# A change to a kernel

A Trainium2 kernel in Tile. Each change is traced through the code before it is run; then its result is given, and at the end why.

## The inputs

From the reference program:

~~~python
D_MODEL = 1024
BATCH = 1
SEQ = 256
DEPTH = 2
N_EVEN = (DEPTH + 1) // 2
N_ODD = DEPTH // 2
GLA_HEADS = 4
GLA_DK = 64
GLA_DV = 128
GLA_GATE_RANK = 16
GLA_GATE_TAU = 16.0
GLA_CHUNK = 64
DSA_HEADS = 4
DSA_HEAD_DIM = 128
IDX_HEADS = 8
IDX_DIM = 64
DSA_TOPK = 256
POOL_WINDOWS = (2, 4, 8, 16)
POOL_GROUPS = 4
POOL_CH = 128
SB_HEADS = 4
SB_HEAD_DIM = 128
BLOCK_Q = 128
ROPE_THETA = 10000.0
NORM_EPS = 1e-6
D_FF = ((8 * D_MODEL + 3 * 256 - 1) // (3 * 256)) * 256
AB_SPLITS = (GLA_HEADS * GLA_DK, GLA_HEADS * GLA_DK, GLA_HEADS * GLA_DV, GLA_GATE_RANK,
             GLA_HEADS * GLA_DV,
             DSA_HEADS * DSA_HEAD_DIM, DSA_HEADS * DSA_HEAD_DIM, DSA_HEADS * DSA_HEAD_DIM,
             IDX_HEADS * IDX_DIM, IDX_DIM, IDX_HEADS)
AB_IN = sum(AB_SPLITS)
D_MIX_AB = GLA_HEADS * GLA_DV + DSA_HEADS * DSA_HEAD_DIM
CD_SPLITS = (POOL_GROUPS * POOL_CH, SB_HEADS * SB_HEAD_DIM, SB_HEADS * SB_HEAD_DIM,
             SB_HEADS * SB_HEAD_DIM)
def setup_inputs(seed=0):
    out = dict(first_inputs(seed))
    for name, value in second_inputs(seed + 1).items():
        if name != "x":
            out[name + "_2"] = value
    return out
def setup_inputs(seed=0):
    import zlib
    import numpy as np
    out = dict(_drawn_inputs(seed))
    spreads = {}
    factors = {'gla_gate_b': 8.0,
     'dsa_q_norm': 5.413,
     'dsa_k_norm': 6.76,
     'sb_q_norm': 5.036,
     'sb_k_norm': 4.875,
     'lambda_q1_2': 6.035,
     'lambda_k1_2': 5.227,
     'lambda_q2_2': 2.91,
     'attn_subln_g_2': 4.968,
     'ffn_norm_g_2': 4.506,
     'final_norm_g_2': 2.716}
    for name, (base, spread) in spreads.items():
        noise = np.random.default_rng([zlib.crc32(name.encode()), seed]).standard_normal(out[name].shape)
        drawn = base * np.exp(spread * noise) if base else spread * noise
        out[name] = __import__('jax').numpy.asarray(drawn.astype(out[name].dtype))
    for name, factor in factors.items():
        out[name] = (out[name] * factor).astype(out[name].dtype)
    return out
~~~

## The kernel

This version passes the check below. Parts that the changes do not touch are left out, as marked.

~~~python
from contextlib import ExitStack, contextmanager
import numpy as np
import concourse.bass as bass
import concourse.tile as tile
from concourse import mybir
from concourse._compat import with_exitstack
F32 = mybir.dt.float32
F32R = mybir.dt.float32r
I32 = mybir.dt.int32
AF = mybir.ActivationFunctionType
ALU = mybir.AluOpType
AX = mybir.AxisListType
PSUM = bass.MemoryType.PSUM
P = 128
D = 1024
KD = 8
S = 256
DFF = 2816
KF = DFF // P
NEXP = 16
CAP = 34
NM = 16
L2 = S + NM
# ... lines 24 to 27 left out
def _constants():
# ... lines 29 to 53 left out
    for which, names in enumerate((("ident", "lt", "ones", "rot", "iota1", "sel4"),
# ... lines 55 to 59 left out
        arrs.append(np.concatenate([np.asarray(parts[n], np.float32) for n in names], axis=1))
# ... lines 61 to 64 left out
    t = np.arange(S)
    band = np.zeros((4, S, S), np.float32)
# ... lines 67 to 80 left out
NROW = 768
def _pack(v):
# ... lines 83 to 97 left out
    rows = [a["gla_out_norm"][0], a["dsa_q_norm"][0], a["dsa_k_norm"][0], a["attn_subln_g_2"][0],
            a["lambda_q1_2"][0], a["lambda_k1_2"][0], a["lambda_q2_2"][0], a["lambda_k2_2"][0]]
    out["rows"] = np.concatenate([x.reshape(-1) for x in rows])
    out["ada0"] = a["ada_w"][0, :, :5120].reshape(KD, P, 5, 2, 512).transpose(2, 3, 1, 0, 4)
# ... lines 102 to 109 left out
    out["gate"] = np.concatenate([a["gla_gate_up"][0], a["gla_gate_b"]], axis=0)
# ... lines 111 to 124 left out
    out["cst"], out["cst1"], out["rope2"], out["band"] = CONST[0], CONST[1], ROPE2, BAND
    return {n: np.ascontiguousarray(x) for n, x in out.items()}
@with_exitstack
def tile_kernel(ctx: ExitStack, tc: tile.TileContext, A: dict, out: bass.AP, dbg=None):
    nc = tc.nc
    dbg = dbg or {}
    def dump(name, ap):
        if name in dbg:
            nc.gpsimd.dma_start(dbg[name], ap)
    def pool(name, bufs=1, **kw):
        return tc.tile_pool(name=name, bufs=bufs, reuse_waits="tile", **kw)
    con = ctx.enter_context(tc.tile_pool(name="con", bufs=1))
    small = ctx.enter_context(tc.tile_pool(name="small", bufs=4))
    xT = con.tile([P, KD, L2], F32, name="xT")
# ... lines 139 to 144 left out
    csts = [cst0, None]
    def C(n):
        which, o, w = COFF[n]
        return csts[which][:, o:o + w]
# ... lines 149 to 155 left out
    def rstd_of(ss, n, width, gain=None, parts=P):
        m = small.tile([P, 8], F32, name="rs_m")
        nc.vector.tensor_scalar(m[:parts, :n], ss, 1.0 / width, EPS, op0=ALU.mult, op1=ALU.add)
# ... lines 159 to 164 left out
    def squares(ps, sqp, ntok, col=0, first=True, tag="nt", bufs=5, atag="sqa", abufs=1):
        c0 = NM if ntok == 2 else 0
        acc = sqp.tile([P, L2 - c0], F32, name="sqa", tag=atag, bufs=abufs)
        sqs = [acc]
        def mm(t, start, stop):
            for i, (t0, n) in enumerate(TOK[:ntok]):
                nc.tensor.matmul(ps[:n, col + i:col + i + 1], t[:, t0 - c0:t0 - c0 + n], C("ones")[:, 0:1],
                                 start=start and i == 0, stop=stop, skip_group_check=True)
        def f(d):
            if d:
                sqs.append(sqp.tile([P, L2 - c0], F32, name="sq", tag=tag, bufs=bufs))
            nc.scalar.activation(sqs[d], xT[:, d, c0:], AF.Square)
            if 2 <= d < KD - 1:
                nc.vector.tensor_tensor(acc, acc, sqs[d - 1], ALU.add)
            if d == KD - 1:
                mm(acc, first, False)
                mm(sqs[d - 1], False, False)
                mm(sqs[d], False, True)
        return f
    def rstd_tok(ps, ntok, col=0):
        m = small.tile([P, 8], F32, name="rs_m")
        r = small.tile([P, 8], F32, name="rs_rt", bufs=2)
        if ntok == 3:
            nc.vector.memset(m[:, 2:3], 1.0)
            nc.vector.tensor_scalar(m[:NM, 2:3], ps[:NM, col + 2:col + 3], 1.0 / D, EPS, op0=ALU.mult, op1=ALU.add)
        nc.vector.tensor_scalar(m[:, :2], ps[:, col:col + 2], 1.0 / D, EPS, op0=ALU.mult, op1=ALU.add)
        nc.gpsimd.tensor_tensor(r[:, :ntok], m[:, :ntok], mhalf[:, :ntok], ALU.pow)
        return r
    def rstd_rows(r, R, ntok, pin=False):
        for i, (t0, n) in enumerate(TOK[:ntok]):
            m = nc.tensor.matmul(R[:, t0:t0 + n], r[:n, i:i + 1].to_broadcast([n, P]), ident[:n, :n], start=True,
                                 stop=True)
            if pin and i == 0:
                tc.keep_in_program_order(m)
    @contextmanager
    def behind(instrs):
        with ExitStack() as g:
            for ins in instrs or ():
                g.enter_context(tc.issue_after(ins))
            yield
    class Weights:
        def __init__(self, plan, load, wsp, ahead=2, depth=3):
            self.plan, self.load, self.wsp, self.ahead, self.depth = list(plan), load, wsp, ahead, depth
            self.raws, self.cur, self.q = [], [], []
            self.n, self.pend, self.bg, self.gate, self.hold, self.last = 0, [], [], None, False, None
        def fill(self):
            while self.plan and len(self.raws) < self.depth - 1:
                src, width = self.plan.pop(0)
                raw = self.load(src)
                self.raws.append([raw[:, o:o + width] for o in range(0, raw.shape[1], width)])
        def more(self):
            if not self.cur:
                self.fill()
                if not self.raws:
                    return False
                self.cur = self.raws.pop(0)
                self.fill()
            raw = self.cur.pop(0)
            n = raw.shape[1]
            hi = self.wsp.tile([P, 1024], F32R, name="whi")
            lo = self.wsp.tile([P, 1024], F32R, name="wlo")
            with behind(self.gate):
                a = nc.scalar.copy(hi[:, :n], raw)
                b = nc.vector.tensor_tensor(lo[:, :n], raw, hi[:, :n].bitcast(F32), ALU.subtract)
            self.gate, self.last = None, (a.ins, b.ins)
            self.q.append((hi[:, :n], lo[:, :n]))
            return True
        def later(self, fn, d=1):
            self.pend.append((self.n + d, fn))
# ... lines 234 to 248 left out
        def next(self):
            while len(self.q) < self.ahead + 1 and self.more():
# ... lines 251 to 253 left out
    def mm3(ps, xh, xl, wh, wl, first, last, **kw):
        nc.tensor.matmul(ps, xh, wh, start=first, stop=False, **kw)
        nc.tensor.matmul(ps, xh, wl, start=False, stop=False, **kw)
        nc.tensor.matmul(ps, xl, wh, start=False, stop=last, **kw)
    def mm3w(ps, xh, xl, wh, wl, first, last, **kw):
        nc.tensor.matmul(ps, wh, xh, start=first, stop=False, **kw)
        nc.tensor.matmul(ps, wh, xl, start=False, stop=False, **kw)
        nc.tensor.matmul(ps, wl, xh, start=False, stop=last, **kw)
    def run_block1():
        with ExitStack() as b1:
            adap = b1.enter_context(pool("adap", 2))
            hp = b1.enter_context(pool("hp", 1))
            rawp = b1.enter_context(pool("rawp", 5))
            b1p = b1.enter_context(pool("b1p", 1))
            psm = b1.enter_context(pool("psm", 4, space=PSUM))
            pst = b1.enter_context(pool("pst", 2, space=PSUM))
            psa = b1.enter_context(pool("psa", 2, space=PSUM))
            csts[1] = b1p.tile([P, CONST[1].shape[1]], F32, name="cst1")
            def load_raw(src):
                t = rawp.tile([P, 2048], F32, name="raw")
                v = t[:, :src.shape[1] * src.shape[2]]
                nc.sync.dma_start(v.rearrange("p (a b) -> p a b", a=src.shape[1]), src)
                return v
            TS = [slice(tt * P, (tt + 1) * P) for tt in range(2)]
            XC = slice(NM, L2)
            posi = b1p.tile([P, 2], I32, name="posi")
            rows = b1p.tile([P, NROW], F32, name="rows")
            gup = b1p.tile([17, S], F32, name="gup")
# ... lines 282 to 291 stand in the diff
            def halves(src):
                return [(src[:, k:k + 4], 1024) for k in (0, 4)]
            def pairs(src, n):
                return [(src[:, k:k + 2], 1024) for k in range(0, n, 2)]
            plan = [(A["abs"][:, k:k + 4], 688) for k in (0, 4)] + halves(A["abw"][0]) + [(A["abk"], 1024)]
            for i in range(1, 6):
                plan += halves(A["abw"][i])
            plan += pairs(A["abo"], KD)
            def ffn_plan(layer):
                return [c for j in range(DFF // 256) for c in halves(A["w1"][layer, j])] + pairs(A["w2"][layer], KF)
            plan += ffn_plan(0)
            for i in range(4):
                plan += halves(A["cdw"][i])
            plan += pairs(A["cdo"], KD) + ffn_plan(1) + [(A["win2"][0][:, :4], 1024)]
            W = Weights(plan, load_raw, wsp, depth=5)
            later = W.later
            def linear(hh, hl, width, evac):
                ps = [psm.tile([P, 512], F32, name="mm") for _ in range(2)]
                nk = 4 if width == 256 else 2
                for pc in range(KD // nk):
                    wh, wl = W.next()
                    for tt in range(2):
                        for q in range(nk):
                            k = pc * nk + q
                            sl = slice(q * width, (q + 1) * width)
                            mm3(ps[tt][:, :width], hh[:, k, TS[tt]], hl[:, k, TS[tt]], wh[:, sl], wl[:, sl],
# ... lines 318 to 320 left out
            def linear_out(act, nk, g, ntok):
                ps = [psm.tile([P, 2, S], F32, name="mm") for _ in range(4)]
# ... lines 323 to 328 left out
                for k in range(nk - 2):
                    W.hold = k >= nk - 8
                    it = [(k, *W.next())]
                    for d in range(KD):
                        run(it, d)
                it = [(k, *W.next()) for k in range(nk - 2, nk)]
                st = psa.tile([P, 512], F32, name="ps_st", tag="sa")
                sq = squares(st, b1p, ntok)
                for d in range(KD):
                    run(it, d)
                    nc.vector.scalar_tensor_tensor(xT[:, d, XC], ps[d // 2][:, d % 2], g[:, d:d + 1], xT[:, d, XC],
                                                   op0=ALU.mult, op1=ALU.add)
                    sq(d)
                return st
            csil = b1p.tile([P, KD], F32, name="csil")
            nc.scalar.activation(csil, V("c"), AF.Silu)
            crep = b1p.tile([P, KD, 32], F32, name="crep")
            nc.vector.tensor_copy(crep, csil[:, :, None].to_broadcast([P, KD, 32]))
            mod = {}
            def ada_cols(layer, part, pc):
                t = mod[layer, part] = b1p.tile([P, KD], F32, name=f"mod{layer}{part}")
                bias = V(f"ab{layer}")[:, part * 8:part * 8 + 8]
                nc.vector.tensor_tensor(t, pc, bias, ALU.add)
                if part in (1, 4):
                    w = V(f"{'mn' if part == 1 else 'fn'}{layer}")
                    nc.vector.scalar_tensor_tensor(t, t, 1.0, w, op0=ALU.add, op1=ALU.mult)
            def ada_half(pc, half, raws):
# ... lines 356 to 360 left out
                sa = b1p.tile([P, 512], F32, name="ada_sb", tag="ada_acc")
                nc.scalar.copy(sa, pa)
                for q in range(4):
                    nc.tensor.matmul(pc[:, half * 4 + q:half * 4 + q + 1], sa[:, q * P:(q + 1) * P],
                                     C("sel4"), start=True, stop=True)
            def ada_first(part, raws, between=None):
                pc = psa.tile([P, 512], F32, name="ps_ac", tag="sa")
                for half in range(2):
                    ada_half(pc, half, raws[half * 2:half * 2 + 2])
                    if half == 0 and between is not None:
                        between()
                ada_cols(0, part, pc[:, :8])
            def ada_pe(part):
                raws = []
                def load(half):
                    for k in (0, 4):
                        t = adap.tile([P, 2048], F32, name="raw_a")
                        nc.sync.dma_start(t.rearrange("p (a b) -> p a b", a=4), A["ada0"][part, half][:, k:k + 4])
                        raws.append(t)
                box = []
                def step(half):
                    if half == 0:
                        box.append(b1p.tile([P, KD], F32, name="ada_sums"))
                    pc = pst.tile([P, 512], F32, name="tr")
                    ada_half(pc, 0, raws[half * 2:half * 2 + 2])
                    nc.vector.tensor_copy(box[0][:, half * 4:half * 4 + 4], pc[:, :4])
                    if half == 0:
# ... lines 388 to 394 left out
            def ada_load():
                if ada_src:
                    l, p_, c = ada_src.pop(0)
                    t = adap.tile([P, 2048], F32, name="raw_a")
                    nc.sync.dma_start(t.rearrange("p (a b) -> p a b", a=2), A["ada"][l, p_, c])
                    ada_raw.append(t)
            def ada_step(layer, part, k, box):
                def f():
                    if k == 0:
                        box.append(b1p.tile([P, D], F32, name="ada_acc"))
# ... lines 405 to 408 left out
                    else:
                        nc.vector.scalar_tensor_tensor(acc, w, csil[:, k:k + 1], acc, op0=ALU.mult, op1=ALU.add)
# ... lines 411 to 422 left out
            W.bg += [None] * 7
            for p_ in (2, 3, 4):
                W.bg += ada_pe(p_)
            W.bg += [ada_load, ada_load]
            for l_, p_ in ada_parts:
                box = []
                for k in range(KD):
                    W.bg += [ada_step(l_, p_, k, box)] + [None] * (k in (1, 4, 7))
                W.bg.append(ada_sum(l_, p_, box))
            def need(layer, part):
                while (layer, part) not in mod:
                    W.background()
                return mod[layer, part]
            def norm_apply(R, layer, which, pre=None):
                a, b = need(layer, 1 if which == 0 else 4), need(layer, 0 if which == 0 else 3)
                hh = hp.tile([P, KD, S], F32R, name="hT_hi")
                hl = hp.tile([P, KD, S], F32R, name="hT_lo")
                for k in range(KD):
                    t = b1p.tile([P, S], F32, name="nt", bufs=5)
                    nc.vector.scalar_tensor_tensor(t, xT[:, k, XC], a[:, k:k + 1], R[:, XC], op0=ALU.mult, op1=ALU.mult)
                    i1 = nc.scalar.activation(hh[:, k], t, AF.Identity, bias=b[:, k:k + 1])
                    i2 = nc.vector.scalar_tensor_tensor(hl[:, k], t, b[:, k:k + 1], hh[:, k].bitcast(F32), op0=ALU.add,
                                                        op1=ALU.subtract)
                    if k == 1:
                        W.gate, W.hold = (i1.ins, i2.ins), False
                return hh, hl
            def norm_rows(st):
                r = rstd_tok(st, 2)
                R = psa.tile([P, 512], F32, name="ps_R", tag="sa")
                rstd_rows(r, R, 2)
                return R
            def half_mix(p, tags):
                return [p.tile([P, 4, S], F32R, name=f"mix_{t}", tag=t) for t in tags]
            def to_mixT(m, tt, src):
# ... lines 457 to 463 left out
                nc.vector.tensor_tensor(ml[:, :, TS[tt]], tr3, dst.bitcast(F32), ALU.subtract)
            def ffn(layer, st, ntok):
                R = norm_rows(st)
                hh, hl = norm_apply(R, layer, 1)
                with ExitStack() as fx:
                    gp = fx.enter_context(pool("gp", 1))
                    gh = gp.tile([P, KF, S], F32R, name="gT_hi")
                    gl = gp.tile([P, KF, S], F32R, name="gT_lo")
                    for j in range(DFF // 256):
                        ps = [psm.tile([P, 512], F32, name="mm") for _ in range(2)]
                        for pc in range(4):
                            wh, wl = W.next()
                            for ft in range(2):
                                for q in range(2):
                                    k = pc * 2 + q
                                    for u in range(2):
                                        sl = slice(q * 512 + u * 256 + ft * P, q * 512 + u * 256 + (ft + 1) * P)
                                        mm3w(ps[ft][:, u * 256:(u + 1) * 256], hh[:, k], hl[:, k], wh[:, sl], wl[:, sl],
                                             k == 0 and u == 0, k == KD - 1, skip_group_check=True)
                        for ft in range(2):
                            f = 2 * j + ft
                            sg = gp.tile([P, 256], F32, name="sg", bufs=2)
                            nc.scalar.activation(sg, ps[ft][:, :256], AF.Silu)
                            nc.vector.tensor_tensor(sg, ps[ft][:, 256:], sg, ALU.mult)
                            nc.scalar.copy(gh[:, f], sg)
                            nc.vector.tensor_tensor(gl[:, f], sg, gh[:, f].bitcast(F32), ALU.subtract)
                    return linear_out(lambda k: (gh[:, k], gl[:, k]), KF, need(layer, 5), ntok)
            def head_rstd(ps):
                ss = small.tile([P, 4], F32, name="hss")
                jk = b1p.tile([P, P], F32, name="junk")
                for h in range(4):
                    nc.scalar.activation(jk, ps[:, h * P:(h + 1) * P], AF.Square, accum_out=ss[:, h:h + 1])
                return rstd_of(ss, 4, 128)
            def ab_mixer(mx):
                mp = mx.enter_context(pool("mp", 1))
                tp = mx.enter_context(pool("tp", 2))
                posf = mp.tile([P, 2], F32, name="posf")
                nc.vector.tensor_copy(posf, posi)
                ang = mp.tile([P, 2, 64], F32, name="ang")
                for tt in range(2):
                    nc.vector.tensor_scalar(ang[:, tt], C("invf"), posf[:, tt:tt + 1], None, op0=ALU.mult)
                kk = mp.tile([P, 2, 64], F32, name="kk")
                nc.vector.tensor_scalar(kk, ang, 0.15915494309189535, 12582912.0, op0=ALU.mult, op1=ALU.add)
                nc.vector.tensor_scalar(kk, kk, -12582912.0, None, op0=ALU.add)
                c1, c2 = 6.28125, 0.0019350051879882812
                c3 = 6.283185307179586 - c1 - c2
                for cc in (c1, c2, c3):
                    nc.vector.scalar_tensor_tensor(ang, kk, -cc, ang, op0=ALU.mult, op1=ALU.add)
                nc.vector.tensor_scalar(ang, ang, 3.1415925, -3.1415925, op0=ALU.min, op1=ALU.max)
                sin = mp.tile([P, 2, 64], F32, name="sin")
                cos = mp.tile([P, 2, 64], F32, name="cos")
                nc.scalar.activation(sin, ang, AF.Sin)
                nc.scalar.activation(cos, ang, AF.Sin, scale=0.5)
                nc.vector.tensor_tensor(cos, cos, cos, ALU.mult)
                nc.vector.tensor_scalar(cos, cos, -2.0, 1.0, op0=ALU.mult, op1=ALU.add)
                tabs = {}
                ci = mp.tile([P, 2, 32], F32, name="ci")
                si = mp.tile([P, 2, 2, 32], F32, name="si")
                bias = mp.tile([P, P], F32, name="cbias")
                def tables():
                    for n in ("dq", "dk"):
                        w = row(n)
                        tcs = mp.tile([P, 2, 2, 64], F32, name=f"tc_{n}")
                        tsn = mp.tile([P, 2, 2, 64], F32, name=f"ts_{n}")
                        for h in range(2):
                            wh = w[:, None, h * 64:(h + 1) * 64].to_broadcast([P, 2, 64])
                            nc.vector.tensor_tensor(tcs[:, :, h], cos, wh, ALU.mult)
                            nc.vector.tensor_tensor(tsn[:, :, 1 - h], sin, wh, ALU.mult)
                        nc.vector.tensor_scalar(tsn[:, :, 0], tsn[:, :, 0], -1.0, None, op0=ALU.mult)
                        tabs[n] = (tcs, tsn)
                ev = cos.rearrange("p t (i two) -> p t i two", two=2)[:, :, :, 0]
                es = sin.rearrange("p t (i two) -> p t i two", two=2)[:, :, :, 0]
                nc.vector.tensor_copy(ci, ev)
                nc.vector.tensor_scalar(si[:, :, 0], es, -1.0, None, op0=ALU.mult)
# ... lines 538 to 567 stand in the diff
                glT = mp.tile([32, S], F32, name="glT")
                gq = mp.tile([P, 2, S], F32, name="gq", tag="at")
                nc.gpsimd.memset(glT, 1.0)
                def ev_small(tt, ps):
                    nc.vector.tensor_scalar(iw[:, tt], ps[:, 64:72], (8 ** -0.5) * (64 ** -0.5), None, op0=ALU.mult)
                    gl_ = tp.tile([P, 16], F32, name="gl_")
                    nc.vector.tensor_copy(gl_, ps[:, 72:88])
                    nc.scalar.mul(gq[:, tt], ps[:, 88:344], 0.125)
                    ik2 = tp.tile([P, 2, 2, 32], F32, name="ik2")
                    m2 = tp.tile([P, 2, 32], F32, name="ikm")
                    pv = ps[:, :64].rearrange("p (h i) -> p h i", h=2)
                    nc.vector.tensor_tensor(ik2[:, 0], pv, ci[:, tt, None, :].to_broadcast([P, 2, 32]), ALU.mult)
                    for h in range(2):
                        nc.vector.tensor_tensor(m2[:, h], pv[:, 1 - h], si[:, tt, h], ALU.mult)
                    nc.vector.tensor_tensor(ik2[:, 0], ik2[:, 0], m2, ALU.add)
                    nc.vector.tensor_copy(ik2[:, 1], ik2[:, 0])
                    def t():
# ... lines 585 to 601 left out
                iqT = mp.tile([P, 4, S], F32, name="iqT")
# ... lines 603 to 605 left out
                ga = mp.tile([P, 2, S], F32, name="ga")
                dec = mp.tile([P, 2, 4], F32, name="dec")
                ee = mp.tile([P, 2, 2, S], F32, name="ee")
                ee2 = mp.tile([P, 2, 2, S], F32, name="ee2")
                e1, e2, e3, e4 = ee[:, 0], ee[:, 1], ee2[:, 0], ee2[:, 1]
                def decay1():
                    pz = psa.tile([P, 512], F32, name="ps_z", tag="sa")
                    for tt in range(2):
                        nc.tensor.matmul(pz[:, tt * 256:(tt + 1) * 256], glT[:17, TS[tt]], gup, start=True, stop=True)
                    ab_ = t5("ab_")
                    nc.scalar.activation(ab_, pz, AF.Abs)
                    nc.scalar.activation(ab_, ab_, AF.Exp, scale=-1.0)
                    nc.scalar.activation(ab_, ab_, AF.Ln, bias=1.0)
                    nc.vector.scalar_tensor_tensor(ga.rearrange("p a b -> p (a b)"), pz, 0.0, ab_, op0=ALU.min,
                                                   op1=ALU.subtract)
                    later(lambda: decay2(0), 2)
                def decay2(tt):
                    pb = psa.tile([P, 512], F32, name="ps_b", tag="sa")
                    nc.tensor.matmul(pb[:, :256], C("gb"), ga[:, tt], start=True, stop=True)
                    nc.tensor.matmul(pb[:, 256:], C("gm"), ga[:, tt], start=True, stop=True)
                    pl = psa.tile([P, 512], F32, name="ps_l", tag="sa")
# ... lines 627 to 632 left out
                    nc.scalar.activation(e2[:, tt], pb[:, 256:], AF.Exp, scale=-1.0)
# ... lines 634 to 638 left out
                linear(hh, hl, 344, ev_small)
                later(tables)
                vg = mp.tile([P, 2, 512], F32, name="vg")
                linear(hh, hl, 512, lambda tt, ps: nc.scalar.copy(vg[:, tt], ps))
                qkaT = mp.tile([P, 2, 2, S], F32, name="qkaT")
                qaT, kaT = qkaT[:, 0], qkaT[:, 1]
                qkd = mp.tile([P, 2, 2, S], F32, name="qkd")
# ... lines 646 to 668 left out
                def gla_state(cn=0):
                    tt, b0 = cn // 2, (cn % 2) * 64
                    pk = psa.tile([P, 512], F32, name="ps_kv", tag="sa")
# ... lines 672 to 676 left out
                    for s2 in range(2):
# ... lines 678 to 681 left out
                        for pr_ in range(2):
                            nc.vector.scalar_tensor_tensor(gst[cn + 1][hs, pr_, s2], gst[cn][hs, pr_, s2],
                                                           dec[hs, pr_, cn:cn + 1], pk[hs, pr_ * P:(pr_ + 1) * P],
                                                           op0=ALU.mult, op1=ALU.add)
# ... lines 686 to 690 left out
                def gla_at(tt):
# ... lines 692 to 694 left out
                    for s2 in range(2):
                        hs = slice(s2 * 64, (s2 + 1) * 64)
                        pa = psa.tile([P, 512], F32, name="ps_at", tag="sa")
# ... lines 698 to 700 left out
                        nc.vector.copy_predicated(at4[:, :, s2], C("gb").bitcast(I32)[:, None, :].to_broadcast([P, 2, P]),
# ... lines 702 to 705 left out
                def gla_out(tt, at):
                    po = psa.tile([P, 512], F32, name="ps_og", tag="sa")
# ... lines 708 to 729 left out
                linear(hh, hl, 256, ev_gqk)
                def ev_iq(tt, ps):
# ... lines 732 to 735 left out
                    nc.vector.tensor_tensor(m1, v, ci[:, tt, None, None, :].to_broadcast([P, 8, 2, 32]), ALU.mult)
                    for h in range(2):
                        nc.vector.tensor_tensor(m2[:, :, h], v[:, :, 1 - h],
                                                si[:, tt, h, None, :].to_broadcast([P, 8, 32]), ALU.mult)
                    nc.vector.tensor_tensor(m1_, m1_, m2_, ALU.add)
                    transpose_to(iqT[:, :, TS[tt]], m1_, then=(lambda: later(lambda: indexer(0))) if tt else None)
                def ev_qk(n, dst):
                    def f(tt, ps):
# ... lines 744 to 756 left out
                        nc.vector.tensor_tensor(m1, v, tcs[:, tt, None].to_broadcast([P, 4, 2, 64]), ALU.mult)
                        for h in range(2):
                            nc.vector.tensor_tensor(m2[:, :, h], v[:, :, 1 - h],
                                                    tsn[:, tt, None, h].to_broadcast([P, 4, 64]), ALU.mult)
                        nc.vector.tensor_tensor(m1_, m1_, m2_, ALU.add)
                        last = n == "dk" and tt == 1
                        transpose_to(dst[:, :, TS[tt]], m1_, then=(lambda: later(lambda: dsa(0))) if last else None)
                    return f
                scs = [mp.tile([P, (tt + 1) * P], F32, name=f"sc{tt}") for tt in range(2)]
                def indexer(step):
# ... lines 767 to 770 left out
                    pr = [psa.tile([P, 512], F32, name="ps_rel", tag="sa") for _ in range(2)]
# ... lines 772 to 774 left out
                    for s2 in range(2):
                        h = hp_ * 2 + s2
                        rl = tp.tile([P, S], F32, name="rl")
# ... lines 778 to 780 left out
                        else:
                            nc.vector.scalar_tensor_tensor(sc, rl[:, :n], iw[:, tt, h:h + 1], sc,
                                                           op0=ALU.mult, op1=ALU.add)
                    if step < 7:
                        later(lambda: indexer(step + 1))
                    if hp_ == 3:
                        nc.vector.tensor_tensor(sc[:, tt * P:n], sc[:, tt * P:n], bias, ALU.add)
                        later(lambda: top(tt, 0))
                def top(tt, rnd):
# ... lines 790 to 799 left out
                    nc.vector.tensor_tensor(sc[:, tt * P:n], sc[:, tt * P:n], bias, ALU.min)
# ... lines 801 to 803 left out
                def dsa(u):
# ... lines 805 to 808 left out
                    lg = tp.tile([P, S], F32, name="lg")
                    nc.vector.scalar_tensor_tensor(lg[:, :n], pl[:, :n], rq[:, tt, h:h + 1], scs[tt],
                                                   op0=ALU.mult, op1=ALU.add)
                    nc.vector.tensor_reduce(mx_[:, u:u + 1], lg[:, :n], axis=AX.X, op=ALU.max, negate=True)
                    nc.scalar.activation(lg[:, :n], lg[:, :n], AF.Exp, bias=mx_[:, u:u + 1],
# ... lines 814 to 826 left out
                def dsa_pv(tt):
                    po = psa.tile([P, 512], F32, name="ps_o", tag="sa")
# ... lines 829 to 835 left out
                    nc.vector.tensor_tensor(od.rearrange("p (h d) -> p h d", h=4),
                                            po.rearrange("p (h d) -> p h d", h=4),
                                            rc[:, :, None].to_broadcast([P, 4, P]), ALU.mult)
                    dump(f"odsa{tt}", od)
                    later(lambda: to_mixT(m_dsa, tt, od))
                linear(hh, hl, 512, ev_iq)
                qT = mp.tile([P, 4, S], F32, name="qT", tag="ee")
                linear(hh, hl, 512, ev_qk("dq", qT))
                kT = mp.tile([P, 4, S], F32, name="kT", tag="gst")
                linear(hh, hl, 512, ev_qk("dk", kT))
# ... lines 846 to 851 left out
                linear(hh, hl, 512, ev_gr)
                vd = mp.tile([P, 2, 512], F32, name="vd", tag="qkaT")
                linear(hh, hl, 512, lambda tt, ps: nc.scalar.copy(vd[:, tt], ps))
                m_dsa = half_mix(hp, ("hT_hi", "hT_lo"))
                W.flush()
# ... lines 857 to 859 left out
            def cd_mixer(mx, st):
                R = norm_rows(st)
                hh, hl = norm_apply(R, 1, 0)
                dump("h1", hh.bitcast(F32))
                mp = mx.enter_context(pool("mp1", 1))
                tp = mx.enter_context(pool("tp1", 2))
                qT = mp.tile([P, 4, S], F32, name="qT1")
                kT = mp.tile([P, 4, S], F32, name="kT1")
                band = mp.tile([P, 4, 384], F32, name="band")
                pw = mp.tile([P, 4, P], F32, name="poolw")
                nc.gpsimd.dma_start(band.rearrange("p a b -> p (a b)"), A["band"])
                nc.gpsimd.dma_start(pw, A["poolw"])
# ... lines 872 to 895 left out
                ltb = C("lt")[:, None, :].to_broadcast([P, 4, P])
# ... lines 897 to 899 left out
                def stick_z(h0):
                    for h in (h0, h0 + 1):
                        pz = psa.tile([P, 512], F32, name="ps_z1", tag="sa")
# ... lines 903 to 905 left out
                    later(lambda: stick_z(2) if h0 == 0 else stick_l())
                def stick_l():
                    nc.scalar.activation(l, z, AF.Abs)
                    nc.scalar.activation(l, l, AF.Exp, scale=-1.0)
                    nc.scalar.activation(l, l, AF.Ln, bias=1.0)
                    later(stick_sp)
                def stick_sp():
                    nc.vector.scalar_tensor_tensor(sp, z, 0.0, l, op0=ALU.max, op1=ALU.add)
                    diag(sp, nc.vector)
                    later(lambda: stick_f(0), 2)
                def stick_f(h0):
                    if h0 == 0:
                        nc.vector.scalar_tensor_tensor(z, z, 0.0, l, op0=ALU.min, op1=ALU.subtract)
                    for h in (h0, h0 + 1):
                        pf = psa.tile([P, 512], F32, name="ps_f1", tag="sa")
# ... lines 921 to 923 left out
                        nc.vector.tensor_tensor(z[:, h], z[:, h], pf[:, :384], ALU.subtract)
                    nc.scalar.activation(l[:, h0:h0 + 2], z[:, h0:h0 + 2], AF.Exp)
                    if h0 == 0:
# ... lines 927 to 931 left out
                linear(hh, hl, 512, ev(qT, V("sbq"), 128 ** -0.5))
                linear(hh, hl, 512, ev(kT, V("sbk"), None))
                m_pool = half_mix(mp, ("mp_hi", "mp_lo"))
                def pool_g(g):
# ... lines 936 to 941 left out
                    def f():
# ... lines 943 to 947 left out
                        nc.vector.tensor_tensor(m_pool[1][:, g], yy, m_pool[0][:, g].bitcast(F32), ALU.subtract)
# ... lines 949 to 955 left out
                linear(hh, hl, 512, ev_u)
                linear(hh, hl, 512, lambda tt, ps: nc.scalar.copy(vs[:, tt], ps))
                m_sb = half_mix(hp, ("hT_hi", "hT_lo"))
                W.flush()
                for tt in range(2):
                    po = psa.tile([P, 512], F32, name="ps_o1", tag="sa")
# ... lines 962 to 968 left out
                    dump(f"osb{tt}", ob)
                    later(lambda tt=tt, ob=ob: to_mixT(m_sb, tt, ob))
                return lambda k: [t[:, k % 4] for t in (m_pool if k < 4 else m_sb)]
            with ExitStack() as mx:
                mix = ab_mixer(mx)
                st = linear_out(mix, KD, need(0, 2), 2)
            dump("xm0", xT[:, :, XC])
            st = ffn(0, st, 2)
            dump("xf0", xT[:, :, XC])
            nc.sync.dma_start(wr, A["router"])
            nc.sync.dma_start(rope, A["rope2"])
            lm = row("lam").rearrange("p (a b c) -> p a b c", a=2, b=2)
            lv = b1p.tile([P, 2, 64], F32, name="lv")
            ls = b1p.tile([P, 2], F32, name="ls")
            nc.vector.tensor_tensor(lv, lm[:, :, 0], lm[:, :, 1], ALU.mult)
            nc.vector.tensor_reduce(ls, lv, axis=AX.X, op=ALU.add)
            tc.keep_in_program_order(nc.scalar.activation(ls, ls, AF.Exp))
            nc.scalar.copy(subln, row("subln"))
            nc.vector.tensor_tensor(nlam, ls[:, 1:2], ls[:, 0:1], ALU.subtract)
            nc.vector.tensor_scalar(nlam, nlam, -LAM_INIT, None, op0=ALU.add)
            with ExitStack() as mx:
                mix = cd_mixer(mx, st)
                st = linear_out(mix, KD, need(1, 2), 2)
            dump("xm1", xT[:, :, XC])
            st = ffn(1, st, 3)
            dump("xf1", xT[:, :, XC])
            return rstd_tok(st, 3), W.q
# ... lines 996 to 998 left out
    with ExitStack() as late:
        rawp = late.enter_context(pool("rawp2", NSLOT))
        rawx = late.enter_context(pool("rawx", 1))
        psm = late.enter_context(pool("psm2", 4, space=PSUM))
        pst = late.enter_context(pool("pst2", 1, space=PSUM))
        pso = late.enter_context(pool("pso2", 1, space=PSUM))
        psa = late.enter_context(pool("psa2", 2, space=PSUM))
        def load_raw(src, p=rawp, tag="raw2"):
            t = p.tile([P, 4096], F32, name="raw2", tag=tag)
            if len(src.shape) == 4:
                v = t.rearrange("p (a b c) -> p a b c", a=src.shape[1], b=src.shape[2])
            else:
                t = t[:, :src.shape[1] * src.shape[2]]
                v = t.rearrange("p (a b) -> p a b", a=src.shape[1])
            nc.sync.dma_start(v, src)
            return t
        ps_l = [None]
        def run_mixer2():
            with ExitStack() as b2:
                mp = b2.enter_context(pool("mp2", 1))
                tp = b2.enter_context(pool("tp2", 2))
                W = Weights([(A["win2"][0][:, 4:], 1024)] + [(A["win2"][i], 1024) for i in (1, 2, 3, 5, 4)]
                            + [(A["wout2"][i], 1024) for i in range(2)], load_raw, wsp, ahead=2, depth=NSLOT + 1)
                W.q = list(head)
                later = W.later
                W.fill()
                R = psa.tile([P, 512], F32, name="ps_R", tag="sa")
                rstd_rows(r_x2, R, 3)
                hx = rawx.tile([P, 2, KD, L2], F32R, name="h2T", tag="x0")
                hh, hl = hx[:, 0], hx[:, 1]
                for k in range(KD):
                    t = tp.tile([P, L2], F32, name="ta", bufs=4)
                    nc.vector.scalar_tensor_tensor(t, xT[:, k], V("mn2")[:, k:k + 1], R[:, :L2], op0=ALU.mult,
                                                   op1=ALU.mult)
                    i1 = nc.scalar.copy(hh[:, k], t)
                    i2 = nc.vector.tensor_tensor(hl[:, k], t, hh[:, k].bitcast(F32), ALU.subtract)
                    if k == 1:
                        W.gate = (i1.ins, i2.ins)
                dump("hn2", hh.bitcast(F32))
                def in_proj(evac):
                    ps = [psm.tile([P, 512], F32, name="mm") for _ in range(4)]
                    for pc in range(4):
                        wh, wl = W.next()
                        for b in range(4):
                            for q in range(2):
                                k = pc * 2 + q
                                sl = slice(q * 512 + b * P, q * 512 + (b + 1) * P)
                                mm3w(ps[b][:, :L2], hh[:, k], hl[:, k], wh[:, sl], wl[:, sl], k == 0, k == KD - 1)
# ... lines 1047 to 1055 left out
                def ev_rope(dst, last):
                    def f(b, ps):
                        t = dst[:, b]
                        nc.scalar.copy(t, ps)
                        def g():
                            pr = psa.tile([P, 512], F32, name="ps_rot", tag="sa")
# ... lines 1062 to 1065 left out
                            nc.vector.tensor_tensor(t, t, m, ALU.add)
# ... lines 1067 to 1082 left out
                def att(u):
# ... lines 1084 to 1091 left out
                    for j in range(2):
                        ss = psa.tile([P, 512], F32, name="ps_s2", tag="sa")
# ... lines 1094 to 1099 left out
                        nc.scalar.activation(e[j], ss[:, :L2], AF.Exp, scale=0.125, bias=mx_[:, j:j + 1],
# ... lines 1101 to 1110 left out
                    nc.vector.scalar_tensor_tensor(e[0], e[1], rc_[:, 1:2], e[0], op0=ALU.mult, op1=ALU.add)
# ... lines 1112 to 1136 left out
                def att_n(i, po, t0, n):
# ... lines 1138 to 1154 left out
                    def g():
# ... lines 1156 to 1162 left out
                        nc.vector.tensor_tensor(mal[:, :, t0:t0 + m], tr3, dst.bitcast(F32), ALU.subtract)
# ... lines 1164 to 1176 left out
                def ev_cc(b, ps):
# ... lines 1178 to 1180 left out
                    for j in (1, 2):
                        nc.vector.scalar_tensor_tensor(y, u[:, j:j + L2], cw[:, j, b:b + 1], y, op0=ALU.mult, op1=ALU.add)
                def ev_cb(b, ps):
# ... lines 1184 to 1186 left out
                    nc.vector.tensor_tensor(mcl[:, b], y, mch[:, b].bitcast(F32), ALU.subtract)
                in_proj(ev_cc)
                in_proj(ev_cb)
                W.flush()
# ... lines 1191 to 1194 left out
                sq = squares(pl, tp, 3, col=3 * NEXP, first=False, tag="ta", bufs=4)
                for d in range(KD):
                    ps = psm.tile([P, 512], F32, name="mm")
                    wh, wl = W.next()
# ... lines 1199 to 1202 left out
                    nc.vector.tensor_tensor(xT[:, d], xT[:, d], ps[:, :L2], ALU.add)
                    def lg(d=d):
                        for i, (t0, n) in enumerate(TOK):
                            nc.tensor.matmul(pl3[:n, i], xT[:, d, t0:t0 + n], wr[:, d], start=d == 0 and i == 0,
                                             stop=d == KD - 1, skip_group_check=True)
                    mms.append(lg)
                    sq(d)
# ... lines 1210 to 1212 left out
                dump("x2", xT)
        nc.vector.tensor_tensor(wr, wr, V("fn2")[:, :, None].to_broadcast([P, KD, NEXP]), ALU.mult)
        run_mixer2()
        wide.close()
        with ExitStack() as b3:
# ... lines 1218 to 1221 left out
            def load_e(src):
                nload[0] += 1
                w = "rrr021rrww"[(nload[0] - 1) % 10]
                if w in "rw":
                    return load_raw(src, rawp if w == "r" else raww)
                return load_raw(src, rawx, "x" + w)
            def p1(n):
                return psa.tile([P, 512], F32, name=n, tag="sa")
            pl = ps_l[0]
            pl3 = pl[:, :3 * NEXP].rearrange("p (a b) -> p a b", a=3)
            r3 = rstd_tok(pl, 3, col=3 * NEXP)[:, :3]
# ... lines 1233 to 1235 left out
            def bc(t, n=3):
                return t[:, :, None].to_broadcast([P, n, NEXP])
# ... lines 1238 to 1240 left out
            nc.vector.tensor_tensor(af[:, :2], pl3[:, :2], bc(mx[:, :2], 2), ALU.subtract)
            nc.vector.tensor_scalar(af[:NM, 2], pl3[:NM, 2], mx[:NM, 2:3], None, op0=ALU.subtract)
            for i in range(3):
                n = TOK[i][1]
                nc.scalar.activation(af[:n, i], af[:n, i], AF.Exp, scale=r3[:n, i:i + 1], accum_out=mx[:n, i:i + 1])
            nc.vector.reciprocal(mx, mx)
            nc.vector.tensor_tensor(af, af, bc(mx), ALU.mult)
            dump("aff", af)
# ... lines 1249 to 1255 left out
            for k0 in (0, 4):
                for i in range(3):
                    t0, n = TOK[i]
                    tr = psm.tile([P, 512], F32, name="mm")
                    for q in range(4):
                        nc.tensor.transpose(tr[:n, q * P:(q + 1) * P], xT[:, k0 + q, t0:t0 + n], ident)
# ... lines 1262 to 1270 left out
            nc.vector.tensor_tensor_scan(cum, wk, wk, 0.0, op0=ALU.add, op1=ALU.bypass)
# ... lines 1272 to 1289 left out
            def gather_half(oh, xg, ne, k0):
# ... lines 1291 to 1297 left out
                nc.vector.tensor_tensor(xg[:, k0:k0 + 4, :w], pg[:, :4 * w].rearrange("p (k c) -> p k c", k=4),
                                        V("fn2")[:, k0:k0 + 4, None].to_broadcast([P, 4, w]), ALU.mult)
            def gather_aff(e0, ne, xg):
                sa = ep.tile([P, 2, 2, CAP], F32, name="sa")
                for i in range(2):
                    for j in range(ne):
                        nc.vector.tensor_scalar(sa[:, i, j], C("iota1"), pos[:, i, e0 + j:e0 + j + 1],
                                                af[:, i, e0 + j:e0 + j + 1], op0=ALU.is_equal, op1=ALU.mult)
                for j in range(ne):
                    gather[e0 + j] = (xg, j * CAP, sa[:, :, j])
# ... lines 1308 to 1315 left out
            for e in range(NEXP):
                xg, c0, sa = gather[e] if e else (xg0, 0, None)
                cs = slice(c0, c0 + CAP)
                pg = [psm.tile([P, 512], F32, name="mm") for b in range(4)]
                for k in range(KD):
                    if e == 0 and k == 1:
                        gather_half(oh0, xg0, 1, 4)
                        gather_aff(0, 1, xg0)
                        sa = gather[0][2]
                    w = load_e(A["egu"][e, k])
# ... lines 1326 to 1330 left out
                sT = ep.tile([P, S], F32, name="sT")
                pt = pst.tile([P, 512], F32, name="tr")
                for tt in range(2):
                    nc.tensor.transpose(pt[:CAP, tt * P:(tt + 1) * P], sa[:, tt], ident)
                nc.scalar.copy(sT[:CAP], pt[:CAP, :S])
                nc.vector.tensor_copy(sT[64:64 + CAP], pt[:CAP, :S])
# ... lines 1337 to 1351 left out
                for j in range(4):
                    wd = load_e(A["edown"][e, j])
# ... lines 1354 to 1362 left out
                for d2 in range(4):
                    b0 = (d2 // 2) * 64
                    pc = psa.tile([P, 2, S], F32, name="ps_c", tag="sa")
# ... lines 1366 to 1368 left out
                    xs = xT[:, d2 * 2:d2 * 2 + 2, NM:]
                    nc.vector.tensor_tensor(xs, xs, pc, ALU.add)
                    if e == NEXP - 1:
                        if d2 == 0:
                            psy = pst.tile([P, 512], F32, name="tr")
                            sq = squares(psy, ep, 2, tag="hb", bufs=2, atag="sT")
                        for d in (d2 * 2, d2 * 2 + 1):
                            sq(d)
            r = rstd_tok(psy, 2)
            R = p1("ps_R")
# ... lines 1379 to 1400 left out
~~~

## The check

Each version is built for the chip and then run in the instruction-level simulator with its race detector on. The run must end, and the outputs must be finite and agree with the reference within bounds. A version can fail by a data race, a semaphore race, a deadlock, NaN or inf, wrong values, a read of memory that it has not written, or a refusal by the build. The simulator fills memory that was never written with NaN and refuses most reads of bytes that still belong to an earlier tile. Tile gives a tile its slot at its first write; tiles of one tag take their slots in the order in which the code first writes them, while other ready work may be reordered; a deadlock over slots is found when the kernel is built.

## Change 1, to the kernel above

~~~diff
--- before.py
+++ after.py
@@ -282,10 +282,9 @@
             nc.sync.dma_start(posi, A["pos"])
             nc.sync.dma_start(vec, A["vec"])
             nc.sync.dma_start(cst0, A["cst"])
-            first = [load_raw(A["ada0"][0, half][:, k:k + 4]) for half in range(2) for k in (0, 4)]
+            first = [load_raw(A["ada0"][1, half][:, k:k + 4]) for half in range(2) for k in (0, 4)]
             nc.sync.dma_start(xT, A["x"])
-            nc.sync.dma_start(csts[1], A["cst1"])
-            first.append(load_raw(A["ada0"][1, 0][:, :4]))
+            first.append(load_raw(A["ada0"][0, 0][:, :4]))
             def row(n):
                 o, w = ROWS[n]
                 return rows[:, o:o + w]
@@ -538,30 +537,34 @@
                 nc.vector.tensor_copy(si[:, :, 1], es)
                 nc.vector.tensor_scalar(bias, C("ge"), -1.0, -NEG, op0=ALU.add, op1=ALU.mult)
                 st = psa.tile([P, 512], F32, name="ps_st", tag="sa")
-                ada_first(0, first[:4])
+                ada_first(1, first[:4])
                 sq = squares(st, b1p, 2)
                 for d in range(KD):
                     sq(d)
-                first.extend(load_raw(A["ada0"][1, half][:, k:k + 4]) for half, k in ((0, 4), (1, 0), (1, 4)))
+                first.extend(load_raw(A["ada0"][0, half][:, k:k + 4]) for half, k in ((0, 4), (1, 0), (1, 4)))
+                W.more()
+                nc.sync.dma_start(csts[1], A["cst1"])
+                W.more()
+                split = W.last
                 nc.sync.dma_start(rows, A["rows"].rearrange("(a n) -> a n", a=1).to_broadcast([P, NROW]))
                 nc.sync.dma_start(gup, A["gate"])
-                W.more()
-                W.more()
                 r = rstd_tok(st, 2)
                 R = psm.tile([P, 512], F32, name="mm")
+                xs = adap.tile([P, 2048], F32, name="raw_a").rearrange("p (k t) -> p k t", k=KD)
                 def norm_first():
                     rstd_rows(r, R, 2, pin=True)
-                ada_first(1, first[4:], norm_first)
-                a, b = mod[0, 1], mod[0, 0]
-                xs = adap.tile([P, 2048], F32, name="raw_a").rearrange("p (k t) -> p k t", k=KD)
-                for k in range(KD):
-                    nc.vector.tensor_tensor(xs[:, k], xT[:, k, XC], R[:, XC], ALU.mult)
+                    for k in range(KD):
+                        nc.vector.scalar_tensor_tensor(xs[:, k], xT[:, k, XC], mod[0, 1][:, k:k + 1], R[:, XC],
+                                                       op0=ALU.mult, op1=ALU.mult)
+                ada_first(0, first[4:], norm_first)
+                b = mod[0, 0]
                 hh = hp.tile([P, KD, S], F32R, name="hT_hi")
                 hl = hp.tile([P, KD, S], F32R, name="hT_lo")
                 for k in range(KD):
-                    nc.scalar.activation(hh[:, k], xs[:, k], AF.Identity, scale=a[:, k:k + 1], bias=b[:, k:k + 1])
-                    nc.vector.tensor_scalar(xs[:, k], xs[:, k], a[:, k:k + 1], b[:, k:k + 1], op0=ALU.mult, op1=ALU.add)
-                    nc.vector.tensor_tensor(hl[:, k], xs[:, k], hh[:, k].bitcast(F32), ALU.subtract)
+                    with behind(split):
+                        nc.scalar.activation(hh[:, k], xs[:, k], AF.Identity, bias=b[:, k:k + 1])
+                        nc.vector.scalar_tensor_tensor(hl[:, k], xs[:, k], b[:, k:k + 1], hh[:, k].bitcast(F32),
+                                                       op0=ALU.add, op1=ALU.subtract)
                 dump("h0", hh.bitcast(F32))
                 ikT = mp.tile([P, S], F32, name="ikT")
                 iw = mp.tile([P, 2, 8], F32, name="iw")
~~~

### Trace

1. The diff, hunk by hunk.
   - Setup hunk: `first` now holds four raw tiles of adaLN part 1, then one of part 0. `nc.sync.dma_start(csts[1], A["cst1"])` is removed from this place.
   - Mixer hunk, loads: `ada_first(1, first[:4])` runs first, and the three further raws are part 0. Two `W.more()` calls move up, the `csts[1]` DMA sits between them, and `split = W.last` is new. The `rows` and `gup` DMAs come after.
   - Mixer hunk, arithmetic: `xs` (adap tag `raw_a`) is now filled inside `norm_first` with the gain `mod[0, 1]` included. `hh` and `hl` come from `xs` plus `b` under `behind(split)`.

2. Raw slots: `rawp` has 5. `first[0..3]` take slots 0-3 and `first[4]` takes slot 4. The three extras reuse 0-2 once `ada_first(1, first[:4])` has read them, and that call precedes them.
   The first `W.more()` calls `fill` with depth 5, giving four raws w0..w3. It pops w0, then fills w4.
   w0 takes slot 3, freed by the same call. w1 takes slot 4, freed by half 0 of `ada_first(0, ...)`. w2..w4 take slots 0-2, freed by half 0 and half 1 of that call.
   Does `ada_first(0, ...)` need anything that waits for w1..w4? It reads `first[4:]`, `csil`-derived data and `C("sel4")`, none of which comes from W. w0 is 4 x 344 = 1376 wide and splits into 688 + 688, so both `W.more()` calls use w0 only. No cycle over slots appears here.

3. Does `behind(split)` close a loop? `split` is the pair a, b of the second `W.more()`: one ScalarE copy and one VectorE subtract. They read half two of w0, which needs only slot 3. The `hh` activation is on ScalarE and the `hl` operation on VectorE, each placed after the one on its own engine. Neither of the pair reads `hh` or `hl`, so the edges point forward only.

4. Order of `mod`. `norm_first` reads `mod[0, 1]` while half 0 of `ada_first(0, ...)` has just ended. `ada_first(1, ...)` ended with `ada_cols(0, 1, ...)`, which sets `t = mod[layer, part]`, and it ran earlier. `part in (1, 4)` gives (1 + scale) * weight, as before. `b = mod[0, 0]` follows `ada_first(0, ...)`. The names are bound in time.

5. Values. Old: hh = a*(x*R) + b. New: xs = (x*a)*R, hh = xs + b, hl = (xs + b) - hh. `scalar_tensor_tensor` with `[P,1]` columns and R in PSUM has one PSUM tensor input, within the Trainium skill's limit of one PSUM tensor input on VectorE. This is the form already in `norm_apply`. Only rounding differs.

6. PSUM tag `sa`, 2 slots. `ada_first(1)` writes its `pc` before `squares` writes `st`. The next `pc`, for part 0, takes the slot of the first `pc`, whose last reader is `ada_cols(0, 1, ...)`. R is in `psm`. The pool of the `pa` inside `ada_half` is in lines left out, and that call's form is unchanged. Nothing new contends.

7. The moved load: who writes `csts[1]` before its first read? `C(n)` returns `csts[which][:, o:o + w]`. The naming loop prints its first tuple whole: `("ident", "lt", "ones", "rot", "iota1", "sel4")`, closed by its bracket. Those are `which` = 0, in `cst0`. A name outside that tuple belongs to the other array, `CONST[1]`, which is the tile `csts[1] = b1p.tile([P, CONST[1].shape[1]], ...)`. The printed `C` offers only these two tiles.

8. Reads through other names come early in `ab_mixer`. For tt = 0 and 1: `nc.vector.tensor_scalar(ang[:, tt], C("invf"), posf[:, tt:tt + 1], ...)`. Further down, before the mixer hunk's first changed line: `nc.vector.tensor_scalar(bias, C("ge"), -1.0, -NEG, ...)`. Neither `invf` nor `ge` is in the first tuple, so both reads are of `csts[1]`.

9. In the old code the DMA into `csts[1]` stood in the setup part of `run_block1`, and `mix = ab_mixer(mx)` was called well after it. Now the only printed write is `nc.sync.dma_start(csts[1], A["cst1"])` after the first new `W.more()`. That is after `ang`, `kk`, `sin`, `cos`, `si` and `bias` have all been emitted.
   Could another line write the tile first? The diff removes the one write before the mixer, and the printed lines from there to `C("invf")` contain none.
   Could the scheduler lift the DMA above the reads? Dependencies are tracked in program order. A write that follows a read of the same bytes of a tile is a write-after-read and waits for that read, so reordering cannot rescue it.

10. Consequence. At tt = 0, `ang` takes `invf` from a tile with no earlier write. That tile gets its slot only at its first write, the later DMA. So the read is of bytes never written in this tile: NaN fill, or a tile without a slot. `sin`, `cos`, `ci`, `si` and the `bias` mask would carry the result. Later uses, such as `gb` and `gm` in `decay2`, come after the DMA and would be sound.

11. Remaining moved reads: `rows` is read by `tables`, called with `later(tables)` after `linear`. `gup` is read by `decay1`, also after its DMA. Both close.

12. Weighing. Slots, edges, arithmetic and PSUM close. The one fault is the `csts[1]` load moved behind `C("invf")` and `C("ge")`; it holds on every schedule because program order itself has the read first. The forecast is that the version fails by a read of memory that was never written. A build-time refusal, or a slot wait that never ends since the write waits for the read, is the less likely face of the same fault.

Verdict before the run: it reads memory that it has not written, or goes out of bounds (chance of passing: 4 in 100).

### Result

The version read memory that it had not written, or went out of bounds.

~~~text
RuntimeError: Attempt to read data for sbuf tensor cst1_94 (id: 14) accessed memory that's uninitialized
~~~

## Trying a fix

Steps 8 to 10 found this fault. `cst1_94` is the tile named `cst1`, held in `csts[1]`; `C("invf")` and `C("ge")` read it before its moved DMA. A repair must place that load before `ab_mixer`; directly after the fifth raw load keeps the adaLN loads ahead of it.

~~~diff
--- before.py
+++ after.py
@@ -286,4 +286,5 @@
             nc.sync.dma_start(xT, A["x"])
             first.append(load_raw(A["ada0"][0, 0][:, :4]))
+            nc.sync.dma_start(csts[1], A["cst1"])
             def row(n):
                 o, w = ROWS[n]
@@ -544,5 +545,4 @@
                 first.extend(load_raw(A["ada0"][0, half][:, k:k + 4]) for half, k in ((0, 4), (1, 0), (1, 4)))
                 W.more()
-                nc.sync.dma_start(csts[1], A["cst1"])
                 W.more()
                 split = W.last
~~~

The only printed write of `csts[1]` then precedes every printed read through `C`, so those reads wait for it. The five raw loads before it fill five free slots, so the load waits for no release. It adds no tile and no space. The remaining risk is a second fault in the reordered part, in `xs`, `behind(split)` or the pinned matmul, which the first error hid; the trace's slot and order checks make that unlikely. Chance of passing: 89 in 100.

The patched version passed the check.

The run confirms that the load now precedes its reads; nothing was run on a chip. The patch cures the fault. It gives up the change's later place for `cst1`, behind w0 to w4. "A repair must place that load before `ab_mixer`" is too strict: the start of `ab_mixer`, ahead of `C("invf")`, would also serve. "Keeps the adaLN loads ahead of it" holds for five raws; the `first.extend` line loads three afterwards.

## Why change 1 failed

The deciding rule comes from the code's order, with Tile's dependency tracking: a load traced after a read of the same bytes is a write after that read, so no schedule moves it ahead. The original kernel was protected by the load in the setup. On a chip (not run) the same order would feed whatever SBUF held into the rope angles and the causal mask, so the harm is real.

The trace in hindsight. Steps 7 to 9 decided it, and they hold. Step 6 left `pa` inside `ada_half` open because its allocation is left out. The result settles the doubt left in steps 10 and 12: the message reports a read of uninitialized memory, not a refusal by the build or a wait for a slot. The patched version keeps the arithmetic, slots and `behind(split)` edges of steps 2 to 6, and the check accepts them.

To carry over. When a change delays the load of a shared constants tile, list every read made through its accessor, here each `C(name)` that resolves to `csts[1]`, and confirm the load is traced before the first one. Tile's tracking cannot make an earlier read wait for a later load.
